# A change to a kernel

A Trainium2 kernel in raw Bass. Each change is traced through the code before it is run; then its result is given, and at the end why.

## The inputs

From the reference program:

~~~python
D_MODEL = 1024
BATCH = 1
SEQ = 256
DEPTH = 2
N_META = 16
D_FF = 2816
NORM_EPS = 1e-6
RET_HEADS = 4
RET_DK = 128
RET_DV = 128
RET_CHUNK = 128
GDN_HEADS = 4
GDN_DK = 128
GDN_DV = 128
GDN_CONV = 4
GDN_CHUNK = 64
GDN_QKV = 2 * GDN_HEADS * GDN_DK + GDN_HEADS * GDN_DV
SWA_HEADS = 8
SWA_KV_HEADS = 2
SWA_DH = 64
SWA_WINDOW = 128
SB_HEADS = 8
SB_DH = 64
ATT_BLOCK = 128
AB_WIDTHS = (RET_HEADS * RET_DK, RET_HEADS * RET_DK, RET_HEADS * RET_DV, RET_HEADS * RET_DV,
             GDN_QKV, GDN_HEADS * GDN_DV, GDN_HEADS, GDN_HEADS)
AB_IN = 2 * RET_HEADS * RET_DK + 2 * RET_HEADS * RET_DV + GDN_QKV + GDN_HEADS * GDN_DV + 2 * GDN_HEADS
AB_OUT = RET_HEADS * RET_DV + GDN_HEADS * GDN_DV
CD_WIDTHS = (SWA_HEADS * SWA_DH, SWA_KV_HEADS * SWA_DH, SWA_KV_HEADS * SWA_DH,
             SB_HEADS * SB_DH, SB_HEADS * SB_DH, SB_HEADS * SB_DH)
CD_IN = SWA_HEADS * SWA_DH + 2 * SWA_KV_HEADS * SWA_DH + 3 * SB_HEADS * SB_DH
_drawn_inputs = setup_inputs
def setup_inputs(seed: int = 0) -> dict:
    key = jax.random.key(seed)
    ks = jax.random.split(key, 16)
    f32 = jnp.float32
    n_even = (DEPTH + 1) // 2
    n_odd = DEPTH // 2
    def dense(k, shape, fan_in):
        return jax.random.normal(k, shape, f32) * fan_in ** -0.5
    x = jax.random.normal(ks[0], (BATCH, SEQ, D_MODEL), f32)
    meta_tokens = jax.random.normal(ks[1], (N_META, D_MODEL), f32)
    norm_gains = 1.0 + 0.01 * jax.random.normal(ks[2], (DEPTH, 6, D_MODEL), f32)
    ffn_w_gate = dense(ks[3], (DEPTH, 2, D_MODEL, D_FF), D_MODEL)
    ffn_w_up = dense(ks[4], (DEPTH, 2, D_MODEL, D_FF), D_MODEL)
    ffn_w_down = dense(ks[5], (DEPTH, 2, D_FF, D_MODEL), D_FF)
    ab_w_in = dense(ks[6], (n_even, D_MODEL, AB_IN), D_MODEL)
    ab_conv_w = dense(ks[7], (n_even, GDN_CONV, GDN_QKV), GDN_CONV)
    ab_a_log = jnp.log(jax.random.uniform(ks[8], (n_even, GDN_HEADS), f32, 1.0, 16.0))
    dt = jnp.exp(jax.random.uniform(ks[9], (n_even, GDN_HEADS), f32, math.log(1e-3), math.log(1e-1)))
    ab_dt_bias = dt + jnp.log(-jnp.expm1(-dt))
    ab_out_norm = 1.0 + 0.01 * jax.random.normal(ks[10], (n_even, GDN_DV), f32)
    ab_w_out = dense(ks[11], (n_even, AB_OUT, D_MODEL), AB_OUT)
    cd_w_in = dense(ks[12], (n_odd, D_MODEL, CD_IN), D_MODEL)
    cd_sinks = jax.random.normal(ks[13], (n_odd, SWA_HEADS), f32)
    cd_w_out = dense(ks[14], (n_odd, CD_OUT, D_MODEL), CD_OUT)
    return {"x": x, "meta_tokens": meta_tokens, "norm_gains": norm_gains,
            "ffn_w_gate": ffn_w_gate, "ffn_w_up": ffn_w_up, "ffn_w_down": ffn_w_down,
            "ab_w_in": ab_w_in, "ab_conv_w": ab_conv_w, "ab_a_log": ab_a_log, "ab_dt_bias": ab_dt_bias,
            "ab_out_norm": ab_out_norm, "ab_w_out": ab_w_out,
            "cd_w_in": cd_w_in, "cd_sinks": cd_sinks, "cd_w_out": cd_w_out}
def setup_inputs(seed=0):
    import zlib
    import numpy as np
    out = dict(_drawn_inputs(seed))
    spreads = {}
    factors = {'ab_out_norm': 8.0, 'cd_sinks': 8.0}
    for name, (base, spread) in spreads.items():
        noise = np.random.default_rng([zlib.crc32(name.encode()), seed]).standard_normal(out[name].shape)
        drawn = base * np.exp(spread * noise) if base else spread * noise
        out[name] = __import__('jax').numpy.asarray(drawn.astype(out[name].dtype))
    for name, factor in factors.items():
        out[name] = (out[name] * factor).astype(out[name].dtype)
    return out
~~~

## The kernel

This version passes the check below. Parts that the changes do not touch are left out, as marked.

~~~python
from contextlib import ExitStack
import concourse.bass as bass
from concourse import mybir
import numpy as np
F32 = mybir.dt.float32
F32R = mybir.dt.float32r
ALU = mybir.AluOpType
ACT = mybir.ActivationFunctionType
AX = mybir.AxisListType
P = 128
N_META = 16
SEQ = 256
T = N_META + SEQ
D = 1024
KD = D // P
FF = 2816
KF = FF // P
EPS = 1e-6
CB = 256
RAW = KD * CB
NR = 6
NW = 4
NPAIR = FF // CB
# ... lines 24 to 44 left out
TOK = [(0, P), (P, P), (2 * P, T - 2 * P)]
AB_FIRST = {"rq": 0, "rk": 512, "rv": 1024, "rg": 1536, "gq": 2048, "gk": 2560, "gv": 3072, "gz": 3584}
# ... lines 47 to 49 left out
AB_CONV = (0, 1, 4, 5, 6, 7)
# ... lines 51 to 57 left out
HS, DH = 8, 64
# ... lines 59 to 94 left out
        self.engine, self.sem, self.n = engine, sem, 0
# ... lines 96 to 99 left out
def build(nc, a, c, out):
# ... lines 101 to 111 left out
    def sem(name):
        return ctx.enter_context(nc.semaphore(name))
    with ctx:
        ring = place[0]
        raw = sb("raw", [NR, RAW])
        w_lo = at("w_lo", [P, NR, RAW], F32R, ring)
        w_hi = sb("w_hi", [NW, RAW], F32R)
        hT = sb("hT", [KD, T])
        yT = sb("yT", [KD, T])
        u_hi = sb("u_hi", [KD, T], F32R)
        u_lo = sb("u_lo", [KD, T], F32R)
# ... lines 123 to 125 left out
        ident = sb("ident", [P])
        ones = sb("ones", [P])
# ... lines 128 to 131 left out
        convw = sb("convw", [4 * 12])
# ... lines 133 to 144 left out
        x_tok = at("x_tok", [P, 3, D], F32, arena)
        g_tok = at("g_tok", [12 * KD, P], F32, arena + 3 * D * 4)
        cw_tok = at("cw_tok", [4 * 12, P], F32, arena + 3 * D * 4 + P * 4)
# ... lines 148 to 199 left out
        ktail, vnew, S = PP[:, 0, 0:8, :], PP[:, 1, 0:HG, :], PP[:, 1, HG:2 * HG, :]
# ... lines 201 to 209 left out
        before = sb("before", [SBW])
# ... lines 211 to 219 left out
        lm = [sb("lm", [4, SBW]),
              yT[:, :, :].rearrange("p m t -> p (m t)")[:, 0:4 * SBW].rearrange("p (h c) -> p h c", c=SBW)]
        assert place[0] <= nc.sbuf_usable_end
        ps = ctx.enter_context(nc.psum_tensor("ps", [P, 8, BANK], F32))
        s_in = sem("inputs_loaded")
        s_const = sem("constants_loaded")
# ... lines 226 to 231 stand in the diff
        s_hi = sem("hi_split")
        s_lo = sem("lo_split")
        s_used = sem("chunk_used")
        s_silu = sem("silu_ready")
        s_hid = sem("hidden_ready")
        s_prod = sem("hidden_product_ready")
# ... lines 238 to 244 left out
        s_h = sem("h_group_ready")
# ... lines 246 to 249 left out
        s_uhi = sem("u_hi_ready")
        s_ulo = sem("u_lo_ready")
# ... lines 252 to 262 left out
        s_cwT = sem("conv_weights_transposed")
        s_cwc = sem("conv_weights_copied")
# ... lines 265 to 377 left out
        def round_out(r, g, z):
            if g == 2:
                bank, c0 = (6 if r == 2 else 7), ((0, P, 0), (0, P, 2 * P), (0, 0, P), (0, 0, 0))[r][z]
            else:
                bank, c0 = ((4 + 2 * g, 5 + 2 * g, 0), (4, 5, 6), (4 + 2 * g, 0, 5 + 2 * g), (0, 0, 4 + g))[r][z], 0
            lo_, hi_ = GROUPS[g]
            return ps[:, bank, c0:c0 + (hi_ - lo_) * P].rearrange("p (n c) -> p n c", c=P)
        def over(col, shape):
            return col.unsqueeze(2).to_broadcast(shape)
        def mask(n, count):
            return masks[:, n:n + 1, :].to_broadcast([P, count, P])
# ... lines 389 to 394 left out
        def rows(n):
            for kind, b, _, _ in subs:
                if b <= n < b + SIZES[kind]:
                    if b + SIZES[kind] == n_chunks and n - b >= 2 * NPAIR:
                        k0, k1 = LAST_ROWS[(n - b - 2 * NPAIR) % len(LAST_ROWS)]
                        return 2 * (k1 - k0)
                    if kind == "ffn" and n - b >= 2 * NPAIR:
                        k0, k1 = THIRDS[(n - b - 2 * NPAIR) % NT]
                        return k1 - k0
                    return KD
        def gain(layer, s, m):
            g = (layer * 6 + s) * KD + m
# ... lines 407 to 411 left out
        def tokens(k):
            return slice(N_META if k == len(subs) - 1 else 0, T)
        def out_tokens(k):
            return slice(N_META if k >= len(subs) - 2 else 0, T)
        def rstd_two(slot, tok=slice(0, T)):
            return rstd[:, slot:slot + 1, tok].to_broadcast([P, 2, tok.stop - tok.start])
        def two(b, tok=slice(0, T)):
            return ps[:, b:b + 2, tok]
        def pair_banks(j):
            return 4 - 4 * (j % 2)
# ... lines 422 to 436 stand in the diff
                dst = raw[:, n % NR, 0:rows(n) * CB].rearrange("p (k c) -> p k c", c=cols)
                sp.dma_start(dst, src).then_inc(s_raw[n % NR], 16)
            for k, (kind, b, layer, f) in enumerate(subs):
                if kind == "ffn":
                    wg = a["ffn_w_gate"][layer, f % 2].rearrange("(k p) c -> p k c", p=P)
                    wu = a["ffn_w_up"][layer, f % 2].rearrange("(k p) c -> p k c", p=P)
                    wd = a["ffn_w_down"][layer, f % 2].rearrange("(k p) c -> p k c", p=P)
# ... lines 444 to 449 stand in the diff
                                         (w_ba[:, :, :], a["ab_w_in"][0, :, AB_CHUNKS * CB:AB_IN].rearrange(
                                             "(k p) c -> p k c", p=P)),
                                         (dt4[:, :], a["ab_dt_bias"].to_broadcast([P, HG])),
                                         (alog4[:, :], a["ab_a_log"].to_broadcast([P, HG])),
                                         (out_norm[:, :], a["ab_out_norm"].rearrange("o p -> p o"))):
                            sp.dma_start(dst, src).then_inc(s_const, 16)
                    load(b + 2 * NPAIR - 2, wg[:, :, FF - CB:FF])
                    load(b + 2 * NPAIR - 1, wu[:, :, FF - CB:FF])
                    if k == len(subs) - 1:
                        sp.dma_start(g_row[:, :], a["norm_gains"][layer, norm_of(k) + 1:norm_of(k) + 2, :].to_broadcast([P, D]))\
                            .then_inc(s_grow, 16)
                        for z in range(2):
                            for i, (k0, k1) in enumerate(LAST_ROWS):
                                load(b + 2 * NPAIR + len(LAST_ROWS) * z + i, wd[:, k0:k1, z * BANK:(z + 1) * BANK], BANK)
                        continue
                    for blk in range(NBLK):
                        for t, (k0, k1) in enumerate(THIRDS):
                            load(b + 2 * NPAIR + NT * blk + t, wd[:, k0:k1, blk * CB:(blk + 1) * CB])
                if kind == "ab":
                    w_in = a["ab_w_in"][0].rearrange("(k p) c -> p k c", p=P)
                    w_out = a["ab_w_out"][0].rearrange("(k p) c -> p k c", p=P)
                    for n, (what, m) in enumerate(AB_ROLE):
                        c0 = AB_FIRST[what] + m * CB
                        load(b + n, w_in[:, :, c0:c0 + CB])
                        if n == 5:
                            sp.wait_ge(s_used, b + 1)
                            sp.wait_ge(s_hsum, k + 1)
                            sp.dma_start(rope[:, :, :], c["c_rope"]).then_inc(s_tab, 16)
                            sp.dma_start(decay[:, :, :], c["c_decay"]).then_inc(s_tab, 16)
                    for i in range(NBLK):
                        c0 = block_at("ab", i) * CB
                        load(b + AB_CHUNKS + i, w_out[:, :, c0:c0 + CB])
                if kind == "cd":
                    w_in = a["cd_w_in"][0].rearrange("(k p) c -> p k c", p=P)
                    w_out = a["cd_w_out"][0].rearrange("(k p) c -> p k c", p=P)
                    for n in range(CD_CHUNKS):
                        load(b + n, w_in[:, :, CD_ORDER[n] * CB:(CD_ORDER[n] + 1) * CB])
                        if n == 4:
                            sp.wait_ge(s_used, b + 1)
                            sp.wait_ge(s_hsum, k + 1)
                            sp.dma_start(window[:, :, :], c["c_window"]).then_inc(s_cdtab, 16)
                            sp.dma_start(before[:, :], c["c_before"]).then_inc(s_cdtab, 16)
                            sp.dma_start(sinks8[:, 1, :], a["cd_sinks"].to_broadcast([P, HS])).then_inc(s_cdtab, 16)
                            for h in range(4):
                                sp.dma_start(sinks2[h * TAIL:(h + 1) * TAIL, :],
                                             a["cd_sinks"][:, 2 * h:2 * h + 2].to_broadcast([TAIL, 2])).then_inc(s_cdtab, 16)
                    for i in range(NBLK):
                        c0 = block_at("cd", i) * CB
                        load(b + CD_CHUNKS + i, w_out[:, :, c0:c0 + CB])
            for t in range(2):
                for z in range(2):
                    cols = slice(z * BANK, (z + 1) * BANK)
                    sp.wait_ge(s_otok, 2 * t + z + 1)
                    sp.dma_start(out[0, t * P:(t + 1) * P, cols], y_tok[:, t, cols]).then_inc(s_out, 16)
            sp.wait_ge(s_out, 64)
        @block.gpsimd
        def _(pool):
            pool.memset(ones[:, :], 1.0).then_inc(s_ones, 1)
            for k, (kind, b, _, _) in enumerate(subs):
                if kind == "ab":
                    pool.wait_ge(s_used, b + 1)
# ... lines 511 to 514 left out
                if kind == "cd":
                    pool.wait_ge(s_used, b + 1)
# ... lines 517 to 524 left out
        def _(act):
            step = Steps(act, s_act)
            def hi(n):
                if n >= n_chunks:
                    return
                act.wait_ge(s_raw[n % NR], 16 * (n // NR + 1))
                if n >= NW:
                    act.wait_ge(s_used, n - NW + 1)
                act.activation(w_hi[:, n % NW, 0:rows(n) * CB], raw[:, n % NR, 0:rows(n) * CB], ACT.Copy)\
                    .then_inc(s_hi, 1)
            def silu(f, j):
                act.wait_ge(s_gs, NPAIR * f + j + 1)
                g = gates[:, j % 2, :, ffn_tokens[f]]
                act.activation(g, g, ACT.Silu).then_inc(s_silu, 1)
            def hidden_hi(f, j):
                act.wait_ge(s_prod, 2 + NPAIR * f + j + 1)
                tok = ffn_tokens[f]
                act.activation(hid_hi[:, slice(2 * j, 2 * j + 2), tok], prod[:, j % 2, :, tok], ACT.Copy)\
                    .then_inc(s_hhi, 1)
            def y_block(k, i, n):
# ... lines 545 to 548 left out
                if last:
                    act.wait_ge(s_ytile, k + 1)
                    act.activation(y_sq[:, q % 2, 0, tok], ps[:, 2 * blk, tok], ACT.Square).then_inc(s_ysq0, 1)
                    act.activation(yT[:, 2 * blk, tok], ps[:, 2 * blk, tok], ACT.Copy,
                                   scale=gain(layer, norm_of(k) + 1, 2 * blk))
                act.wait_ge(s_used, n + 1)
# ... lines 555 to 558 left out
                for m in range(2 * blk + last, 2 * blk + 2):
                    act.activation(yT[:, m, tok], ps[:, m, tok], ACT.Copy, scale=gain(layer, norm_of(k) + 1, m))
            def inverse_root(slot, bank, log_scale, tok=slice(0, T)):
                step.done(act.activation(lnv[:, tok], ps[:, bank, tok], ACT.Ln, bias=EPS, scale=1.0 / D))
                act.activation(rstd[:, slot, tok], lnv[:, tok], ACT.Exp, bias=log_scale, scale=-0.5).then_inc(s_rstd, 1)
            def post_norm(k, kind):
                act.wait_ge(s_ysum, k + 1)
                inverse_root(0, 0, LN_HALF if kind == "ffn" else 0.0, out_tokens(k))
            def pre_norm(k, kind, layer, b):
# ... lines 568 to 579 stand in the diff
                    hi(2)
                hi(b + 3)
                act.wait_ge(s_hsum, k + 1)
                inverse_root(1, sum_bank(kind), 0.0)
            def out_projection(k, b):
                for blk in range(NBLK):
                    hi(b + blk + 3)
                    y_block(k, blk, b + blk)
            def ab(k, b):
# ... lines 589 to 592 left out
                def tap(q):
# ... lines 594 to 598 left out
                    for m in range(2):
                        t = 4 * ("gq", "gk", "gv").index(what) + 2 * half + m
                        ins = act.activation(cacc[:, q % 2, m, :], chunk_of(n)[:, m, :], ACT.Copy, scale=convw[:, 36 + t:37 + t])
# ... lines 602 to 605 left out
                def l2_square(x, m, count):
                    act.activation(l2sq[:, m:m + count, :], x[:, m:m + count, 0:T], ACT.Square).then_inc(s_l2sq, 1)
# ... lines 608 to 614 left out
                def raw_copy(i):
                    n = AB_ROT[i]
                    act.wait_ge(s_used, b + n + 1)
                    act.activation(chunk_of(n), two(AB_BANK[n]), ACT.Copy).then_inc(s_rraw, 1)
                def powers(r, g):
                    lo_, hi_ = GROUPS[g]
                    act.wait_ge(s_round, ROUNDS.index((r, g)) + 1)
                    for z in range(2 if r < 2 else 1):
                        ins = act.activation(PP[:, z, lo_:hi_, :], round_out(r, g, z), ACT.Copy)
                    ins.then_inc(s_P, 1)
                def merge_copy(m):
                    for g, (lo_, hi_) in enumerate(GROUPS[:2]):
                        act.wait_ge(s_w1, 2 * m + g + 1)
                        act.activation(w1[:, lo_:hi_, :], blocks(4 + g, lo_, hi_), ACT.Copy).then_inc(s_w1c, 1)
# ... lines 629 to 631 left out
                def v_new(t):
                    lo_, hi_ = GROUPS[t]
                    act.wait_ge(s_vn, t + 1)
                    act.activation(vnew[:, 0:hi_ - lo_, :], blocks(4, lo_, hi_), ACT.Copy).then_inc(s_vnc, 1)
                def out(t):
                    lo_, hi_ = GROUPS[t]
                    act.wait_ge(s_o, t + 1)
                    act.activation(O[:, lo_:hi_, :], blocks(5, lo_, hi_), ACT.Copy).then_inc(s_oc2, 1)
# ... lines 640 to 646 left out
                def ret_copy(h0):
                    act.wait_ge(s_pv, h0 // 2 + 1)
                    act.activation(ret[:, h0:h0 + 2, :], ps[:, 2:4, 0:T], ACT.Copy).then_inc(s_ret, 1)
# ... lines 650 to 682 left out
                for lo_, hi_ in GROUPS:
                    act.activation(dmat[:, lo_:hi_, :], blocks(4 + lo_ // 4, lo_, hi_), ACT.Copy).then_inc(s_ATc, 1)
# ... lines 685 to 707 left out
                for g, (lo_, hi_) in enumerate(GROUPS[:2]):
                    act.wait_ge(s_XT, g + 1)
                    act.activation(XX[:, 0, lo_:hi_, :], blocks(4 + g, lo_, hi_), ACT.Copy).then_inc(s_XTc, 1)
# ... lines 711 to 726 left out
                for t, (_, n) in enumerate(TOK):
                    act.wait_ge(s_rvT, t + 1)
                    act.activation(rv_tok[0:n, t, :], ps[0:n, (2, 3, 7)[t], :], ACT.Copy).then_inc(s_rvc, 1)
# ... lines 730 to 746 left out
                act.wait_ge(s_used, b + AB_CHUNKS)
                act.activation(u_hi[:, 0:4, :], yT[:, 0:4, :], ACT.Copy).then_inc(s_mhi, 1)
# ... lines 749 to 752 left out
                for z, tok in enumerate((slice(0, 2 * P), slice(2 * P, T))):
                    act.wait_ge(s_oe, z + 2)
                    act.activation(u_hi[:, 4:8, tok], yT[:, 4:8, tok], ACT.Copy).then_inc(s_mhi, 1)
                out_projection(k, b + AB_CHUNKS)
            def cd(k, b):
                def stick_scores(x):
                    act.wait_ge(s_z, x + 1)
                    act.activation(zs[x][:, :, :], ps[:, 4:8, 0:SBW], ACT.Copy, scale=DH ** -0.5).then_inc(s_zc, 1)
# ... lines 761 to 766 left out
                def stick_out(x):
                    act.wait_ge(s_so, x + 1)
                    act.activation(yT[:, 4 + 2 * x:6 + 2 * x, :], two(2), ACT.Copy).then_inc(s_soc, 1)
# ... lines 770 to 789 left out
                for t in range(3):
                    act.activation(sbv_tok[:, t, :], ps[:, 5 + t, :], ACT.Copy).then_inc(s_vTc, 1)
                for u in range(UNITS):
# ... lines 793 to 799 left out
                    if u < 3:
                        for z in range(2):
                            ins = act.activation(probsT[:, 4 * z:4 * z + 4, :], blocks(4 + z, 0, 4), ACT.Copy)
                    else:
                        act.activation(probsT[:, 0:4, :], blocks(4, 0, 4), ACT.Copy)
                        ins = act.activation(probsT[0:16, 4:6, :], ps[0:16, 5, 0:2 * P].rearrange("p (n c) -> p n c", c=P),
                                             ACT.Copy)
# ... lines 807 to 810 left out
                    src = ps[:, 6 + u % 2, :]
                    if u == 0:
                        act.activation(yT[:, 0:4, 0:P], blocks(6, 0, 4), ACT.Copy).then_inc(s_woc, 1)
                    elif u < 3:
                        act.activation(yT[:, 2 * u - 2:2 * u, P:2 * P], blocks(6 + u % 2, 0, 2), ACT.Copy).then_inc(s_woc, 1)
                    else:
                        act.activation(yT[:, 0:4, 2 * P:T], src[:, 0:64].rearrange("p (n c) -> p n c", c=16), ACT.Copy)\
                            .then_inc(s_woc, 1)
                act.wait_ge(s_woc, UNITS)
                act.activation(u_hi[:, 0:4, :], yT[:, 0:4, :], ACT.Copy).then_inc(s_mhi, 1)
                stick_out(1)
                act.wait_ge(s_soc, 2)
                act.activation(u_hi[:, 4:8, :], yT[:, 4:8, :], ACT.Copy).then_inc(s_mhi, 1)
                out_projection(k, b + CD_CHUNKS)
            def last_down(f, b):
                n = b + 2 * NPAIR
                for i in range(2):
                    hi(n + i + 3)
                for t in range(2):
                    for z in range(2):
                        act.wait_ge(s_hT, 2 * t + z + 1)
                        act.activation(h_tok[:, t, z * BANK:(z + 1) * BANK], ps[:, 4 + 2 * t + z, :], ACT.Copy)\
                            .then_inc(s_htok, 1)
                for z in range(2):
                    for i in range(len(LAST_ROWS)):
                        if z or i > 1:
                            hi(n + len(LAST_ROWS) * z + i + 3)
                    for t in range(2):
                        act.wait_ge(s_used, n + len(LAST_ROWS) * (z + 1)) if t else act.wait_ge(s_yt, z + 1)
                        if z:
                            act.wait_ge(s_yts, t + 1)
                        act.activation(y_sq_tok[:, t, :], ps[:, 2 * z + t, :], ACT.Square, accum_out=y_sums[:, t, z:z + 1])\
                            .then_inc(s_yts, 1)
                        if z:
                            act.wait_ge(s_ytot, t + 1)
                            step.done(act.activation(y_root[:, t:t + 1], y_root[:, t:t + 1], ACT.Ln, bias=EPS, scale=1.0 / D))
                            act.activation(y_root[:, t:t + 1], y_root[:, t:t + 1], ACT.Exp, bias=LN_HALF, scale=-0.5)\
# ... lines 848 to 857 stand in the diff
                if kind == "ffn":
                    act.preload_act_table_set(SILU_SET)
                    silu(f, 0)
                    for s in range(1, NPAIR):
                        hi(b + 2 * s + 2)
                        hi(b + 2 * s + 3)
                        hidden_hi(f, s - 1)
                        silu(f, s)
                    hidden_hi(f, NPAIR - 1)
                    hi(b + 2 * NPAIR + 2)
# ... lines 868 to 871 left out
                    for blk in range(NBLK):
                        n = b + 2 * NPAIR + NT * blk
                        for t in range(NT):
                            hi(n + t + 3)
# ... lines 876 to 882 left out
        def _(dve):
            step = Steps(dve, s_dve)
            dve.sem_inc(s_hid, 2)
            dve.sem_inc(s_prod, 2)
            def lo(n):
                if n >= n_chunks:
                    return
                dve.wait_ge(s_hi, n + 1)
                src, dst = raw[:, n % NR, 0:rows(n) * CB], w_lo[:, n % NR, 0:rows(n) * CB]
                dve.tensor_tensor(dst, src, w_hi[:, n % NW, 0:rows(n) * CB].bitcast(F32), ALU.subtract)\
                    .then_inc(s_lo, 1)
            def scale_gate(b, f, j):
                dve.wait_ge(s_used, b + 2 * j + 1)
                dve.wait_ge(s_prod, NPAIR * f + j + 1)
                tok = ffn_tokens[f]
                dve.tensor_tensor(gates[:, j % 2, :, tok], two(pair_banks(j), tok), rstd_two(1, tok), ALU.mult)\
                    .then_inc(s_gs, 1)
            def product(b, f, j):
                dve.wait_ge(s_used, b + 2 * j + 2)
                dve.wait_ge(s_silu, NPAIR * f + j + 1)
                dve.wait_ge(s_hid, NPAIR * f + j + 1)
                tok = ffn_tokens[f]
                to = prod[:, j % 2, :, tok]
                step.done(dve.tensor_tensor(to, gates[:, j % 2, :, tok], two(pair_banks(j) + 2, tok), ALU.mult))
                dve.tensor_tensor(to, to, rstd_two(1, tok), ALU.mult).then_inc(s_prod, 1)
            def hidden_lo(f, j):
                dve.wait_ge(s_hhi, NPAIR * f + j + 1)
                to, tok = slice(2 * j, 2 * j + 2), ffn_tokens[f]
                dve.tensor_tensor(hid_lo[:, to, tok], prod[:, j % 2, :, tok], hid_hi[:, to, tok].bitcast(F32), ALU.subtract)\
# ... lines 912 to 927 left out
            def update_h(k, m0, m1):
                m, tok = slice(m0, m1), out_tokens(k - 1)
                r = rstd[:, 0:1, tok].to_broadcast([P, m1 - m0, tok.stop - tok.start])
                step.done(dve.tensor_tensor(yT[:, m, tok], yT[:, m, tok], r, ALU.mult))
                dve.tensor_tensor(hT[:, m, tok], hT[:, m, tok], yT[:, m, tok], ALU.add).then_inc(s_h, m1 - m0)
            def input_lo(k, layer, g):
                for m in (2 * g, 2 * g + 1):
                    dve.wait_ge(s_uhi, KD * k + m + 1)
                    dve.scalar_tensor_tensor(u_lo[:, m, :], hT[:, m, :], gain(layer, norm_of(k), m),
                                             u_hi[:, m, :].bitcast(F32), ALU.mult, ALU.subtract).then_inc(s_ulo, 1)
            def make_input(k, kind, layer):
                if k:
                    dve.wait_ge(s_rstd, 2 * k)
                    update_h(k, 0, 1)
                    update_h(k, 1, 2)
# ... lines 943 to 949 stand in the diff
                dve.tensor_tensor(h_sq[:, 0, 0, :], h_sq[:, 0, 0, :], h_sq[:, 0, 1, :], ALU.add).then_inc(s_hadd, 1)
            def split_lo(half):
                dve.wait_ge(s_mhi, AB_SPLITS + half + 1)
                m = slice(4 * half, 4 * half + 4)
                dve.tensor_tensor(u_lo[:, m, :], yT[:, m, :], u_hi[:, m, :].bitcast(F32), ALU.subtract).then_inc(s_mlo, 1)
            def out_projection(k, b):
                for blk in range(NBLK):
                    lo(b + blk + 3)
                    add_squares(k, blk)
            def ab(k, b):
# ... lines 960 to 964 left out
                def evac(n):
                    dve.wait_ge(s_used, b + n + 1)
                    dve.tensor_tensor(chunk_of(n), two(AB_BANK[n]), rstd_two(1), ALU.mult).then_inc(s_evac, 1)
                def conv(q):
                    what, half = AB_ROLE[AB_CONV[q]]
                    src = chunk_of(AB_CONV[q])
                    dve.wait_ge(s_tap, q + 1)
                    for d in range(1, 4):
                        for m in range(2):
                            t = 4 * ("gq", "gk", "gv").index(what) + 2 * half + m
                            acc, w = cacc[:, q % 2, m, :], convw[:, (3 - d) * 12 + t:(3 - d) * 12 + t + 1]
                            ins = dve.scalar_tensor_tensor(acc[:, d:T], src[:, m, 0:T - d], w, acc[:, d:T], ALU.mult, ALU.add)
# ... lines 977 to 996 left out
                def off_diagonal(m):
                    for g, (lo_, hi_) in enumerate(GROUPS[:2]):
# ... lines 999 to 1002 left out
                def merged(m):
                    for g, (lo_, hi_) in enumerate(GROUPS[:2]):
# ... lines 1005 to 1008 left out
                        dve.tensor_tensor(XX[:, 1, lo_:hi_, :], XX[:, 1, lo_:hi_, :],
                                          blocks(7 - 2 * g if m < 2 else 6 + g, lo_, hi_), ALU.subtract).then_inc(s_T, 1)
# ... lines 1011 to 1017 left out
                def right_side(t):
# ... lines 1019 to 1023 left out
                    dve.tensor_tensor(R[:, lo_:hi_, :], R[:, lo_:hi_, :], vtmp, ALU.subtract).then_inc(s_rhs, 1)
# ... lines 1025 to 1033 left out
                def out_gated(t):
                    c0, n = TOK[t]
                    dve.wait_ge(s_ot, t + 1)
                    src = blocks((4, 6)[t], 0, 4) if t < 2 else \
# ... lines 1038 to 1104 left out
                for g, (lo_, hi_) in enumerate(GROUPS):
# ... lines 1106 to 1108 left out
                    dve.tensor_tensor(XX[:, 1, lo_:hi_, :], PP[:, 1, lo_:hi_, :],
                                      ident[:, :].unsqueeze(1).to_broadcast([P, n, P]), ALU.add).then_inc(s_X0, 1)
# ... lines 1111 to 1192 left out
                dve.tensor_tensor(u_lo[:, 0:4, :], yT[:, 0:4, :], u_hi[:, 0:4, :].bitcast(F32), ALU.subtract).then_inc(s_mlo, 1)
# ... lines 1194 to 1205 left out
            def cd(k, b):
# ... lines 1207 to 1244 left out
                for st in range(1, CD_CHUNKS + 1):
# ... lines 1246 to 1250 left out
                    dve.wait_ge(s_used, b + st)
                    bank = 2 * ((st - 1) % 2)
                    if c_ == 2:
                        for head in range(2):
                            src = slice(head * DH, (head + 1) * DH)
                            for half in range(2):
                                dve.tensor_tensor(kdup[half * DH:(half + 1) * DH, head, :], ps[src, bank, 0:T],
                                                  rstd[src, 1, :], ALU.mult)
# ... lines 1259 to 1276 left out
                lo(b + CD_CHUNKS + 2)
# ... lines 1278 to 1284 left out
            def last_down(f, b):
                n = b + 2 * NPAIR
                for z in range(2):
                    cols = slice(z * BANK, (z + 1) * BANK)
                    for i in range(len(LAST_ROWS)):
                        lo(n + len(LAST_ROWS) * z + i + 3)
# ... lines 1291 to 1293 left out
                    for t in range(2):
# ... lines 1295 to 1297 left out
                        step.done(dve.tensor_tensor(y_tok[:, t, cols], ps[:, 2 * z + t, :], g_row[:, cols], ALU.mult))
                        if z:
                            dve.wait_ge(s_yroot, t + 1)
                            for x in range(2):
                                c_ = slice(x * BANK, (x + 1) * BANK)
                                dve.scalar_tensor_tensor(y_tok[:, t, c_], y_tok[:, t, c_], y_root[:, t:t + 1], h_tok[:, t, c_],
# ... lines 1304 to 1324 stand in the diff
                    dve.wait_ge(s_rstd, 2 * k + 1)
                    scale_gate(b, f, 0)
                    for s in range(1, NPAIR):
                        product(b, f, s - 1)
                        lo(b + 2 * s + 2)
                        lo(b + 2 * s + 3)
                        scale_gate(b, f, s)
                        hidden_lo(f, s - 1)
                    product(b, f, NPAIR - 1)
                    hidden_lo(f, NPAIR - 1)
                    if k == 0:
                        g0 = (subs[1][2] * 6 + norm_of(1)) * KD
                        dve.wait_ge(s_const, 16 * 8)
                        dve.tensor_tensor(w_ba[:, :, :], w_ba[:, :, :], over(gains[:, g0:g0 + KD], [P, KD, 2 * HG]), ALU.mult)\
                            .then_inc(s_wba, 1)
                    lo(b + 2 * NPAIR + 2)
# ... lines 1341 to 1343 left out
                    for blk in range(NBLK):
                        for t in range(NT):
                            lo(b + 2 * NPAIR + NT * blk + t + 3)
# ... lines 1347 to 1352 left out
        def _(pe):
            def tile(n, m, bank, rhs_hi, rhs_lo, first=True, last=True, tok=slice(0, T)):
                if m == 0:
                    pe.wait_ge(s_lo, n + 1)
                o = ps[:, bank, tok]
                for kk in range(rows(n)):
                    w = slice(kk * CB + m * P, kk * CB + m * P + P)
                    wh, wl = w_hi[:, n % NW, w], w_lo[:, n % NR, w]
                    pe.matmul(o, wh, rhs_hi[:, kk, tok], start=first and kk == 0, stop=False)
                    pe.matmul(o, wh, rhs_lo[:, kk, tok], start=False, stop=False)
                    ins = pe.matmul(o, wl, rhs_hi[:, kk, tok], start=False, stop=last and kk == rows(n) - 1)
                return ins
            def tiles(n, bank, rhs_hi, rhs_lo, first=True, last=True, final=False, between=None,
                      tok=slice(0, T)):
                for m in range(2):
                    ins = tile(n, m, bank + m, rhs_hi, rhs_lo, first, last, tok)
                    if final and m == 0:
                        ins.then_inc(s_ytile, 1)
                    if between and m == 0:
                        between()
                ins.then_inc(s_used, 1)
            def first_tiles(k, n, bank, count):
                for z in range(count):
                    pe.wait_ge(s_lo, n + z + 1)
                tok = tokens(k)
                for g in range(KD // 2 + 1):
                    for lo_pass, g_ in ((False, g), (True, g - 1)):
                        if not 0 <= g_ < KD // 2:
                            continue
                        for kk in (2 * g_, 2 * g_ + 1):
                            pe.wait_ge(s_ulo if lo_pass else s_uhi, KD * k + kk + 1)
                            for z in range(count):
                                for m in range(2):
                                    w = slice(kk * CB + m * P, kk * CB + m * P + P)
                                    wh, wl = w_hi[:, (n + z) % NW, w], w_lo[:, (n + z) % NR, w]
                                    o = ps[:, bank + 2 * z + m, tok]
                                    if lo_pass:
                                        ins = pe.matmul(o, wh, u_lo[:, kk, tok], start=False, stop=kk == KD - 1,
                                                        skip_group_check=True)
                                    else:
                                        pe.matmul(o, wh, u_hi[:, kk, tok], start=kk == 0, stop=False, skip_group_check=True)
                                        pe.matmul(o, wl, u_hi[:, kk, tok], start=False, stop=False, skip_group_check=True)
                ins.then_inc(s_used, count)
            def pair(b, f, j):
                pe.wait_ge(s_prod, NPAIR * f + j + 1)
                tiles(b + 2 * j, pair_banks(j), u_hi, u_lo, tok=ffn_tokens[f])
                tiles(b + 2 * j + 1, pair_banks(j) + 2, u_hi, u_lo, tok=ffn_tokens[f])
            def pre_norm_sum(k, kind):
                o = ps[:, sum_bank(kind), 0:T]
                pe.wait_ge(s_hadd, k + 1)
                pe.matmul(o, ones[:, :], h_sq[:, 0, 0, :], start=True, stop=True).then_inc(s_hsum, 1)
            def post_norm_sum(k):
# ... lines 1405 to 1408 left out
                pe.matmul(ps[:, 0, tok], ones[:, :], y_sq[:, 1, 1, tok], start=False, stop=True).then_inc(s_ysum, 1)
# ... lines 1410 to 1421 left out
            def last_down(f, b):
                for z in range(2):
                    for i, (k0, k1) in enumerate(LAST_ROWS):
                        n = b + 2 * NPAIR + len(LAST_ROWS) * z + i
                        pe.wait_ge(s_lo, n + 1)
                        pe.wait_ge(s_hid, 2 + NPAIR * f + (k1 + 1) // 2)
                        for t in range(2):
                            o, tok = ps[:, 2 * z + t, :], slice(N_META + t * P, N_META + (t + 1) * P)
                            for kk in range(k0, k1):
# ... lines 1431 to 1434 left out
                                ins = pe.matmul(o, hid_lo[:, kk, tok], wh, start=False, stop=kk == KF - 1,
                                                skip_group_check=True)
                            if t == 0 and k1 == KF:
                                ins.then_inc(s_yt, 1)
                        ins.then_inc(s_used, 1)
                        if z == 0 and i == 0:
                            pe.wait_ge(s_prod, 2 + NPAIR * f + NPAIR)
                            for t in range(2):
                                for g in range(2):
                                    for m in range(4):
                                        src = hT[:, 4 * g + m, N_META + t * P:N_META + (t + 1) * P]
# ... lines 1446 to 1449 left out
            def ab(k, b):
# ... lines 1451 to 1458 left out
                def proj(n, m):
                    ins = tile(b + n, m, AB_BANK[n] + m, u_hi, u_lo)
                    if m:
                        ins.then_inc(s_used, 1)
# ... lines 1463 to 1528 left out
                def retention_half(i):
                    pe.wait_ge(s_lo, b + AB_CHUNKS + i + 1)
# ... lines 1531 to 1654 left out
                tails(6, 0, gv, lambda h: ident[:, :]).then_inc(s_vT, 1)
# ... lines 1656 to 1716 left out
                for i in range(2):
                    for m in range(2):
                        ins = half_tile(n + i, 2 * block_at("ab", i), m, 1)
                    ins.then_inc(s_used, 1)
                for i in (2, 3):
                    tiles(n + i, 2 * block_at("ab", i), u_hi, u_lo, final=i == 3)
            def cd(k, b):
# ... lines 1724 to 1755 left out
                def window_scores(u):
                    if u:
                        pe.wait_ge(s_wst, u)
                    for h in range(HS):
                        s_, t_ = h % 2, h // 2
                        q, kk = cq[half(s_), t_, :], kdup[half(s_), h // 4, :]
# ... lines 1762 to 1788 left out
                for t, (k0, _) in enumerate(SB_TILES):
                    for m in range(4):
                        ins = pe.transpose(ps[:, 5 + t, m * P:(m + 1) * P], sbv[:, m, k0:k0 + P], ident[:, :])
                ins.then_inc(s_cvT, 1)
                for u in range(UNITS):
# ... lines 1794 to 1798 left out
                    for m in range(n):
                        src = unit_probs(u)[:, m, :]
                        if u == 0:
                            ins = pe.transpose(ps[:, 4 + m // 4, m % 4 * P:(m % 4 + 1) * P], src, ident[:, :])
                        else:
                            for kt in range((keys + P - 1) // P):
# ... lines 1805 to 1807 left out
                                ins = pe.transpose(o, src[:, kt * P:kt * P + w], ident[:, :])
# ... lines 1809 to 1815 left out
                    for h in range(HS):
                        s_, t_, g_ = h % 2, h // 2, slice(h // 4 * DH, h // 4 * DH + DH)
# ... lines 1818 to 1824 left out
                        elif u == 3:
                            for kt, (_, w) in enumerate(TOK):
# ... lines 1827 to 1832 left out
                for half_ in range(2):
                    pe.wait_ge(s_mlo, AB_SPLITS + half_ + 1)
                    for i in range(2):
                        pe.wait_ge(s_lo, n + i + 1)
                        for m in range(2):
                            ins = half_tile(n + i, 2 * block_at("cd", i), m, half_, out_tokens(k))
                        if half_:
# ... lines 1840 to 1862 stand in the diff
                    tiles(b + 3, pair_banks(1) + 2, u_hi, u_lo, tok=tokens(k))
                    for j in range(2, NPAIR):
                        pair(b, f, j)
                    if k == len(subs) - 1:
                        pe.wait_ge(s_prod, 2 + NPAIR * f + NPAIR - 1)
                        last_down(f, b)
                        break
                    for blk in range(NBLK):
                        pe.wait_ge(s_prod, 2 + NPAIR * f + NPAIR - 1 + (blk > 0))
                        for t, (k0, k1) in enumerate(THIRDS):
                            pe.wait_ge(s_hid, 2 + NPAIR * f + (k1 + 1) // 2)
                            tiles(b + 2 * NPAIR + NT * blk + t, 2 * blk, hid_hi[:, k0:k1, :], hid_lo[:, k0:k1, :],
# ... lines 1875 to 1881 left out
INPUTS = ["x", "meta_tokens", "norm_gains", "ffn_w_gate", "ffn_w_up", "ffn_w_down", "ab_w_in", "ab_conv_w",
# ... lines 1883 to 1894 left out
~~~

## The check

Each version is built for the chip and then run in the instruction-level simulator with its race detector on. The run must end, and the outputs must be finite and agree with the reference within bounds. A version can fail by a data race, a semaphore race, a deadlock, NaN or inf, wrong values, a read of memory that it has not written, or a refusal by the build. The simulator fills memory that was never written with NaN and refuses most reads of bytes that still belong to an earlier tile.

## Change 1, to the kernel above

~~~diff
--- before.py
+++ after.py
@@ -226,6 +226,12 @@
         s_ones = sem("ones_set")
         s_gT = sem("gains_transposed")
         s_gains = sem("gains_ready")
+        s_first = sem("first_tokens_loaded")
+        s_second = sem("second_tokens_loaded")
+        s_meta = sem("meta_tokens_loaded")
+        s_gtok = sem("gain_rows_loaded")
+        s_hia = sem("first_half_hi_split")
+        s_loa = sem("first_half_lo_split")
         s_xT = sem("input_transposed")
         s_xc = sem("input_middle_copied")
         s_raw = [sem(f"raw_loaded_{i}") for i in range(NR)]
@@ -422,15 +428,14 @@
         ffn_tokens = [tokens(k) for k, (kind, _, _, _) in enumerate(subs) if kind == "ffn"]
         def block_at(kind, i):
             return {"ffn": (0, 1, 2, 3), "ab": (0, 1, 2, 3), "cd": (0, 2, 1, 3)}[kind][i]
-        XB = 2
+        X_BANK = ((1, 2), (3, 6))
         @block.sync
         def _(sp):
             sp.dma_start(ident[:, :], c["c_ident"]).then_inc(s_const, 16)
-            sp.dma_start(x_tok[:, 0, :], a["x"][0, 0:P, :]).then_inc(s_in, 16)
-            sp.dma_start(x_tok[:, 1, :], a["x"][0, P:2 * P, :]).then_inc(s_in, 16)
-            sp.dma_start(x_tok[0:N_META, 2, :], a["meta_tokens"]).then_inc(s_in, 16)
-            sp.dma_start(cw_tok[:, :], a["ab_conv_w"][0].rearrange("k (m p) -> (k m) p", p=P)).then_inc(s_in, 16)
-            sp.dma_start(g_tok[:, :], a["norm_gains"].rearrange("l s (m p) -> (l s m) p", p=P)).then_inc(s_in, 16)
+            sp.dma_start(g_tok[:, :], a["norm_gains"].rearrange("l s (m p) -> (l s m) p", p=P)).then_inc(s_gtok, 16)
+            sp.dma_start(x_tok[:, 0, :], a["x"][0, 0:P, :]).then_inc(s_first, 16)
+            sp.dma_start(x_tok[:, 1, :], a["x"][0, P:2 * P, :]).then_inc(s_second, 16)
+            sp.dma_start(x_tok[0:N_META, 2, :], a["meta_tokens"]).then_inc(s_meta, 16)
             def load(n, src, cols=CB):
                 if n >= NR:
                     sp.wait_ge(s_used, n - NR + 1)
@@ -444,6 +449,8 @@
                     for j in range(NPAIR - 1):
                         load(b + 2 * j, wg[:, :, j * CB:(j + 1) * CB])
                         load(b + 2 * j + 1, wu[:, :, j * CB:(j + 1) * CB])
+                        if k == 0 and j == 0:
+                            sp.dma_start(cw_tok[:, :], a["ab_conv_w"][0].rearrange("k (m p) -> (k m) p", p=P)).then_inc(s_in, 16)
                     if k == 0:
                         for dst, src in ((masks[:, :, :], c["c_masks"]), (center[:, :], c["c_center"]),
                                          (head_of[:, :], c["c_head_of"]),
@@ -568,12 +575,18 @@
                 def square(g):
                     act.activation(h_sq[:, g, :, :], hT[:, 2 * g:2 * g + 2, :], ACT.Square).then_inc(s_hsq, 1)
                 for g in range(KD // 2):
+                    if k == 0 and g == 2:
+                        act.activation(w_hi[:, 0, RAW // 2:RAW], raw[:, 0, RAW // 2:RAW], ACT.Copy).then_inc(s_hi, 1)
                     for m in (2 * g, 2 * g + 1):
                         act.wait_ge(s_h, KD * k + m + 1)
                         act.activation(u_hi[:, m, :], hT[:, m, :], ACT.Copy, scale=gain(layer, norm_of(k), m))\
                             .then_inc(s_uhi, 1)
-                    if g >= 2:
+                    if g >= 2 and k:
                         square(g - 2)
+                if k == 0:
+                    hi(1)
+                    square(0)
+                    square(1)
                 square(2)
                 square(3)
                 if k == 0:
@@ -848,10 +861,11 @@
                                 .then_inc(s_yroot, 1)
             act.preload_act_table_set(EXP_SET)
             for g in range(2):
-                act.wait_ge(s_xT, 3 * g + 2)
+                act.wait_ge(s_xT, 3 + g)
                 act.activation(hT[:, 4 * g:4 * g + 4, N_META + P:N_META + 2 * P],
-                               ps[:, XB + 2 + g, :].rearrange("p (m t) -> p m t", m=4), ACT.Copy).then_inc(s_xc, 1)
-                hi(g)
+                               ps[:, X_BANK[1][g], :].rearrange("p (m t) -> p m t", m=4), ACT.Copy).then_inc(s_xc, 1)
+            act.wait_ge(s_raw[0], 16)
+            act.activation(w_hi[:, 0, 0:RAW // 2], raw[:, 0, 0:RAW // 2], ACT.Copy).then_inc(s_hia, 1)
             act.wait_ge(s_gains, 1)
             for k, (kind, b, layer, f) in enumerate(subs):
                 pre_norm(k, kind, layer, b)
@@ -943,7 +957,13 @@
                 for g in range(KD // 2):
                     if k and g + 1 < KD // 2:
                         update_h(k, 2 * g + 2, 2 * g + 4)
+                    if k == 0 and g == 2:
+                        dve.wait_ge(s_hi, 1)
+                        dve.tensor_tensor(w_lo[:, 0, RAW // 2:RAW], raw[:, 0, RAW // 2:RAW],
+                                          w_hi[:, 0, RAW // 2:RAW].bitcast(F32), ALU.subtract).then_inc(s_lo, 1)
                     input_lo(k, layer, g)
+                if k == 0:
+                    lo(1)
                 for g in range(1, KD // 2):
                     dve.wait_ge(s_hsq, KD // 2 * k + g + 1)
                     step.done(dve.tensor_tensor(h_sq[:, 0, :, :], h_sq[:, 0, :, :], h_sq[:, g, :, :], ALU.add))
@@ -1304,21 +1324,24 @@
                                                          ALU.mult, ALU.add).then_inc(s_otok, 1)
             dve.wait_ge(s_gT, 1)
             dve.tensor_copy(gains[:, :], ps[:, 0, 0:12 * KD]).then_inc(s_gains, 1)
-            dve.wait_ge(s_cwT, 1)
-            dve.tensor_copy(convw[:, :], ps[:, 1, 0:4 * 12]).then_inc(s_cwc, 1)
+            for g in range(2):
+                dve.wait_ge(s_xT, g + 1)
+                dve.tensor_copy(hT[:, 4 * g:4 * g + 4, N_META:N_META + P],
+                                ps[:, X_BANK[0][g], :].rearrange("p (m t) -> p m t", m=4))
+            dve.wait_ge(s_xT, 5)
+            for g in range(2):
+                src = ps[:, 7, (2 + g) * P:(2 + g) * P + 4 * N_META].rearrange("p (m t) -> p m t", m=4)
+                dve.wait_ge(s_xc, g + 1)
+                dve.tensor_copy(hT[:, 4 * g:4 * g + 4, 0:N_META], src).then_inc(s_h, 4)
             dve.wait_ge(s_gains, 1)
-            for g in range(2):
-                dve.wait_ge(s_xT, 3 * g + 3)
-                for t, (n, c0) in ((0, (P, N_META)), (2, (N_META, 0))):
-                    src = ps[:, XB + 2 * t + g, 0:4 * n].rearrange("p (m t) -> p m t", m=4)
-                    if t:
-                        dve.wait_ge(s_xc, g + 1)
-                    ins = dve.tensor_copy(hT[:, 4 * g:4 * g + 4, c0:c0 + n], src)
-                ins.then_inc(s_h, 4)
-                lo(g)
+            dve.wait_ge(s_hia, 1)
+            dve.tensor_tensor(w_lo[:, 0, 0:RAW // 2], raw[:, 0, 0:RAW // 2], w_hi[:, 0, 0:RAW // 2].bitcast(F32), ALU.subtract)\
+                .then_inc(s_loa, 1)
             for k, (kind, b, layer, f) in enumerate(subs):
                 make_input(k, kind, layer)
                 if k == 0:
+                    dve.wait_ge(s_cwT, 1)
+                    dve.tensor_copy(convw[:, :], ps[:, 0, P:P + 4 * 12]).then_inc(s_cwc, 1)
                     lo(2)
                 lo(b + 3)
                 if kind == "ffn":
@@ -1840,23 +1863,52 @@
                             ins.then_inc(s_used, 1)
                 for i in (2, 3):
                     tiles(n + i, 2 * block_at("cd", i), u_hi, u_lo, final=i == 3, tok=out_tokens(k))
+            def wake(count):
+                for _ in range(count):
+                    pe.matmul(ps[:, 5, 0:P], ones[:, :], ones[:, :], start=True, stop=True)
+            def first_chunk():
+                for g in range(2):
+                    pe.wait_ge(s_lo, 1) if g else pe.wait_ge(s_hia, 1)
+                    for part, (u_, w_) in enumerate(((u_hi, w_hi), (u_hi, w_lo), (u_lo, w_hi))):
+                        if part == 1 and g == 0:
+                            pe.wait_ge(s_loa, 1)
+                        for kk in range(4 * g, 4 * g + 4):
+                            if part != 1:
+                                pe.wait_ge((s_uhi, s_uhi, s_ulo)[part], kk + 1)
+                            for m in range(2):
+                                w = slice(kk * CB + m * P, kk * CB + m * P + P)
+                                ins = pe.matmul(ps[:, 4 + m, :T], w_[:, 0, w], u_[:, kk, :], start=part == 0 and kk == 0,
+                                                stop=part == 2 and kk == KD - 1, skip_group_check=True)
+                ins.then_inc(s_used, 1)
+            pe.wait_ge(s_ones, 1)
+            wake(9)
             pe.wait_ge(s_const, 16)
-            pe.wait_ge(s_in, 80)
+            pe.wait_ge(s_gtok, 16)
             pe.transpose(ps[:, 0, 0:12 * KD], g_tok[:, :], ident[0:12 * KD, 0:12 * KD]).then_inc(s_gT, 1)
-            pe.transpose(ps[:, 1, 0:4 * 12], cw_tok[:, :], ident[0:4 * 12, 0:4 * 12]).then_inc(s_cwT, 1)
-            for g in range(2):
-                for t, n in enumerate((P, P, N_META)):
+            for t, loaded in enumerate((s_first, s_second)):
+                pe.wait_ge(loaded, 16)
+                for g in range(2):
                     for m in range(4):
-                        src = x_tok[0:n, t, (4 * g + m) * P:(4 * g + m + 1) * P]
-                        ins = pe.transpose(ps[:, XB + 2 * t + g, m * n:(m + 1) * n], src, ident[0:n, 0:n])
+                        src = x_tok[:, t, (4 * g + m) * P:(4 * g + m + 1) * P]
+                        ins = pe.transpose(ps[:, X_BANK[t][g], m * P:(m + 1) * P], src, ident[:, :])
                     ins.then_inc(s_xT, 1)
-            pe.wait_ge(s_ones, 1)
-            pe.wait_ge(s_cwc, 1)
-            pe.wait_ge(s_h, KD)
+            pe.wait_ge(s_meta, 16)
+            for m in range(KD):
+                c0 = (2 + m // 4) * P + m % 4 * N_META
+                ins = pe.transpose(ps[:, 7, c0:c0 + N_META], x_tok[0:N_META, 2, m * P:(m + 1) * P], ident[0:N_META, 0:N_META])
+            ins.then_inc(s_xT, 1)
+            wake(4)
             for k, (kind, b, layer, f) in enumerate(subs):
                 if kind == "ffn":
-                    pe.wait_ge(s_prod, NPAIR * f + 1)
-                    first_tiles(k, b, pair_banks(0), 2)
+                    if k:
+                        pe.wait_ge(s_prod, NPAIR * f + 1)
+                        first_tiles(k, b, pair_banks(0), 2)
+                    else:
+                        first_chunk()
+                        tiles(1, pair_banks(0) + 2, u_hi, u_lo)
+                        pe.wait_ge(s_in, 16)
+                        pe.transpose(ps[:, 0, P:P + 4 * 12], cw_tok[:, :], ident[0:4 * 12, 0:4 * 12]).then_inc(s_cwT, 1)
+                        pe.wait_ge(s_cwc, 1)
                     pe.wait_ge(s_prod, NPAIR * f + 2)
                     tiles(b + 2, pair_banks(1), u_hi, u_lo, between=lambda: pre_norm_sum(k, kind), tok=tokens(k))
                     pe.wait_ge(s_rstd, 2 * k + 1)
~~~

### Trace

1. Hunks in order.
   - Six semaphores are added: s_first, s_second, s_meta, s_gtok, s_hia, s_loa.
   - `XB` becomes `X_BANK = ((1, 2), (3, 6))`, and the input DMAs get separate semaphores.
   - The cw_tok DMA moves behind loads 0 and 1.
   - In ACT pre_norm for k=0, the second half of w_hi slot 0 is split at g=2, hi(1) follows the loop, and the squares come after it.
   - The ACT prologue waits on s_xT 3 and 4, copies banks 3 and 6, and splits the first half of chunk 0.
   - DVE make_input gets the second-half low split at g=2, and lo(1) after the loop.
   - The DVE prologue is reordered, and the convw copy moves after make_input(0), now reading bank 0 columns 128:176.
   - PE gets wake (bank 5), first_chunk (banks 4, 5), transposes into banks 1, 2, 3, 6 and 7, and a late cw transpose.

2. Are the input semaphores counted correctly? One DMA increments each of s_gtok, s_first, s_second, s_meta and s_in by 16, and every wait is for 16. The old shared wait of 80 is gone from the printed code. `s_const` >= 16 must mean ident. The next printed s_const DMAs follow load(19), which waits s_used >= 14, long after PE passed its s_const wait. No other increment can meet it.

3. Transpose counts. For t=0, banks 1 and 2 give s_xT 1 and 2. For t=1, banks 3 and 6 give 3 and 4. Meta gives 5. DVE waits g+1 (1, 2) and reads banks 1 and 2; ACT waits 3+g (3, 4) and reads 3 and 6; DVE waits 5 and reads bank 7. For m=0 the meta column is 256, for m=3 it is 304, for m=4 it is 384, for m=7 it is 432..448. DVE reads 256:320 and 384:448, so all indices match. Every reader touches a bank that PE has finished for that phase. While DVE reads bank 0 for gains, PE fills banks 1 and 2.

4. Does s_h cover all of hT? DVE writes columns 16:144 for both g without an increment, then waits `s_xc` >= g+1 and writes 0:16 with `then_inc(s_h, 4)`. The Trainium skill calls the VectorE queue strict FIFO, so the meta copy's completion follows the two earlier copies. ACT's middle columns 144:272 are complete through s_xc. At m=0 ACT waits s_h 1, reached by the increment to 4; at m=4 it waits 5, reached only by 8, which required s_xc 2. All 272 columns are defined. DVE's own later reads in input_lo wait s_uhi, which descends from s_h, so the same-engine read-after-write is covered too. For gains, DVE keeps `wait_ge(s_gains, 1)` and ACT waits it before the loop.

5. Can the halves of chunk 0 overlap? RAW = 2048, so the halves are 0:1024 and 1024:2048. w_lo is placed at `ring`, the address of raw, so the low split overwrites raw in place. The first-half low write waits s_hia, after ACT has read that half. ACT later reads only raw 1024:2048, and DVE overwrites that after `s_hi` >= 1. No byte is overwritten before its reader. ACT already waited s_raw[0] for the whole chunk, and DVE inherits that through s_hia.

6. Split counters. s_hi: second half gives 1, hi(1) gives 2, hi(2) gives 3, hi(3) gives 4. s_lo: second half 1, lo(1) waits s_hi 2 and gives 2, lo(2) waits 3, lo(3) waits 4. The numbering n+1 survives. Removing `hi(g)` and `lo(g)` for 0 and 1 leaves neither chunk missing nor doubled.

7. first_chunk by hand. At g=0, part 0 waits s_hia and s_uhi 1..4, and its columns reach 3*256+256 = 1024, inside the first half. Part 1 waits s_loa. Part 2 waits s_ulo 1..4. At g=1, s_lo 1 covers w_lo's second half and, through DVE's s_hi wait, w_hi's second half; s_uhi and s_ulo reach 8. Start is set only at part 0, kk=0, once each in banks 4 and 5; no other group opens in either, so no accumulated sum loses its written-bits. All three products over eight kk are present: 24 matmuls per bank. Operands are F32R tensors written by ACT and DVE, as in tile.

8. Does wake harm anything? It reads ones after s_ones, with 128 x 128 F32 operands and 128 columns in bank 5. Nothing reads that result, and first_chunk's start overwrites it. PE matmuls land in issue order by the Trainium skill, so the write order in bank 5 is fixed.

9. `tiles(1, 6, ...)` writes banks 6 and 7. Could ACT or DVE still read them? PE has passed s_uhi 8: ACT's bank 6 copy is earlier in its FIFO, and s_uhi 8 needed s_h 8, incremented by DVE's bank 7 copy. Both are closed. The dropped `pe.wait_ge(s_h, KD)` is replaced by that chain. s_used rises to 1 and then 2; scale_gate(0) needs 1 and reads banks 4, 5; product(0) needs 2 and reads 6, 7. load(6) overwrites slot 0 only after s_used 1, following all reads of it. The omitted s_prod wait for k=0 asked for 1 against an initial 2 and guarded no earlier gate.

10. cw transpose in bank 0. DVE's read of gains there precedes s_gains, then s_uhi, which PE has met. DVE reads columns 128:176 after s_cwT, and PE waits s_cwc before tiles(2) writes bank 0. The bank has one user at each time. convw is first used in ab, far later.

11. Is there a cycle? DVE after make_input waits s_cwT; PE needs first_chunk, then s_lo 2, which lo(1) gives inside make_input, and s_in, which sp issues unblocked after load(1). ACT gives hi(1) before the squares, so lo(1) cannot wait on something behind it. The squares need nothing from PE. DVE then issues lo(2), after s_cwc; PE's tiles(2) waits s_lo 3 and s_hadd 1, both reachable. ACT issues hi(2), hi(3) before s_hsum. At g=2 ACT's split precedes its u_hi for m=4, so DVE's s_hi wait there is met. No cycle appears.

12. Does late use of cw_tok meet another arena tile? cw_tok sits at arena + 12800 bytes. DVE writes gates only after s_cwT, and hidden writes follow through s_prod. h_sq is written by ACT possibly before the cw transpose; its placement is in left-out lines, so an overlap cannot be settled here. That remains the chief residual risk.

13. Space does not grow, and six semaphores are added; the existing total is not visible. The printed code shows no fault. The riskiest new access is PE's writing banks 6 and 7 while the prologue copies might still read them; `pe.wait_ge((s_uhi, s_uhi, s_ulo)[part], kk + 1)` at kk=7 closes it. The forecast is a pass, discounted for h_sq's unseen placement.

Verdict before the run: it passes the check (chance of passing: 86 in 100).

### Result

The version passed the check. It also gave the right result on a Trainium2 chip.

## Why change 1 passed

A near version failed with a data race:

~~~text
PsumBankConflict: PSUM bank conflict (core 0): PE WRITE(ps) and the earlier DVE READ(ps) both use PSUM bank 0, partitions 0-31, and nothing orders them: the earlier instruction is DVE instruction #1 and engine PE is only synchronized with DVE instructions through #0.
Prior Instruction I-1795 : DVE TensorCopy wait:S[gains_transposed]>=1 out=[dt.float32@gains_61_set:[[96, 128], [1, 96]]] in=[dt.float32@ps_set:[[4096, 128], [1, 96]]]  update:S[gains_ready]++1
[cut]
~~~

From that version to this one:

~~~diff
--- before.py
+++ after.py
@@ -1331,5 +1331,5 @@
             dve.wait_ge(s_xT, 5)
             for g in range(2):
-                src = ps[:, 0, (2 + g) * P:(2 + g) * P + 4 * N_META].rearrange("p (m t) -> p m t", m=4)
+                src = ps[:, 7, (2 + g) * P:(2 + g) * P + 4 * N_META].rearrange("p (m t) -> p m t", m=4)
                 dve.wait_ge(s_xc, g + 1)
                 dve.tensor_copy(hT[:, 4 * g:4 * g + 4, 0:N_META], src).then_inc(s_h, 4)
@@ -1866,5 +1866,5 @@
             def wake(count):
                 for _ in range(count):
-                    pe.matmul(ps[:, 7, 0:P], ones[:, :], ones[:, :], start=True, stop=True)
+                    pe.matmul(ps[:, 5, 0:P], ones[:, :], ones[:, :], start=True, stop=True)
             def first_chunk():
                 for g in range(2):
@@ -1896,5 +1896,5 @@
             for m in range(KD):
                 c0 = (2 + m // 4) * P + m % 4 * N_META
-                ins = pe.transpose(ps[:, 0, c0:c0 + N_META], x_tok[0:N_META, 2, m * P:(m + 1) * P], ident[0:N_META, 0:N_META])
+                ins = pe.transpose(ps[:, 7, c0:c0 + N_META], x_tok[0:N_META, 2, m * P:(m + 1) * P], ident[0:N_META, 0:N_META])
             ins.then_inc(s_xT, 1)
             wake(4)
~~~

The tightest place is PSUM bank 0 in the prologue. DVE's `dve.tensor_copy(gains[:, :], ps[:, 0, 0:12 * KD])` reads it after `s_gT`. PE goes on with only load waits: `s_first`, `s_second`, `s_meta`. None of these shows that the gains copy has ended.

In the near version the eight meta transposes wrote `ps[:, 0, c0:c0 + N_META]`. Their columns, 256 to 447, miss columns 0 to 95 of the read, but the bank is the same. The message names the TensorCopy that updates `gains_ready` as the earlier read and says PE is synchronized with DVE only through #0. It does not name the PE instruction by code line; it is likely the first meta transpose.

This version writes and reads the meta tokens in bank 7. `wake` moves to bank 5, so `wake(4)` cannot meet DVE's meta read, which otherwise would also be unordered (not run).

PE's next write to bank 0 is the `cw_tok` transpose. By then `first_chunk` has waited on `s_uhi`, which ACT raises only after `act.wait_ge(s_gains, 1)`, so the read is ordered. The rule is the message's, and the Trainium skill's PSUM page agrees: guard by bank and quadrant, not by address. Before the change, PE waited on `s_cwc` and `s_h` before leaving the prologue.

The trace in hindsight. The forecast was right. Steps 3 and 10 decided it: step 3 puts the meta columns in bank 7, and step 10 orders the gains read before the `cw_tok` transpose through `s_gains` and `s_uhi`. 

Step 3 says "While DVE reads bank 0 for gains, PE fills banks 1 and 2" but does not follow that unordered read past the meta transposes, which is where the near version failed; step 13 named banks 6 and 7 instead. Step 4 takes completion order from "strict FIFO", an inference from the skill's wording.

Step 12 left `h_sq` against `cw_tok` open because its placement is left out. The pass shows no conflict that the simulator flags. Step 13's existing semaphore total was also unseen; the build accepted it.

To carry over. When startup waits are split so that PE runs ahead, take each PSUM bank still being read by DVE or ACT and find the wait that orders PE's next write to that bank, even where the columns are disjoint. Include dummy matmuls such as `wake` in that list.
